# A change to a kernel

A Trainium2 kernel in raw Bass. Each change is traced through the code before it is run; then its result is given, and at the end why.

## The inputs

From the reference program:

~~~python
D_MODEL = 1024
BATCH = 1
SEQ = 512
DEPTH = 1
GDN_HEADS = 4
GDN_HEAD_DIM = 128
GDN_WIDTH = GDN_HEADS * GDN_HEAD_DIM
CONV_WIDTH = 4
CHUNK = 64
SWA_HEADS = 8
SWA_HEAD_DIM = 64
SWA_WIDTH = SWA_HEADS * SWA_HEAD_DIM
DILATED_CONFIGS = ((128, 1), (512, 4), (2048, 16))
BAND_BLOCK = 128
MIX_WIDTH = GDN_WIDTH + SWA_WIDTH
IN_SIZES = (3 * GDN_WIDTH, GDN_WIDTH, GDN_HEADS, GDN_HEADS, SWA_WIDTH, SWA_WIDTH, SWA_WIDTH)
IN_COLS = sum(IN_SIZES)
IN_SPLITS = tuple(int(c) for c in np.cumsum(IN_SIZES)[:-1])
D_FF = 2816
FFN_CONV_WIDTH = 3
RMS_EPS = 1e-6
L2_EPS = 1e-6
SSM_GROUP = 16
SSM_STATE = 64
SSM_WIDTH = D_MODEL // 2
SSM_GROUPS = SSM_WIDTH // SSM_GROUP
HEAD_DIM = 64
N_HEADS = D_MODEL // HEAD_DIM
N_KV = N_HEADS // 4
HPG = N_HEADS // N_KV
ATTN_WIDTH = N_HEADS * HEAD_DIM
KV_WIDTH = N_KV * HEAD_DIM
CMP_BLOCK = 32
CMP_STRIDE = 16
CMP_HIDDEN = 4 * HEAD_DIM
SLC_BLOCK = 64
SLC_TOPK = 16
WINDOW = 512
Q_CHUNK = 64
FORCED_SCORE = 1e4
N_GROUPS = 4
EPS = 1e-6
def setup_inputs(seed=0):
    out = dict(first_inputs(seed))
    for name, value in second_inputs(seed + 1).items():
        if name != "x":
            out[name + "_2"] = value
    return out
def setup_inputs(seed=0):
    import zlib
    import numpy as np
    out = dict(_drawn_inputs(seed))
    spreads = {}
    factors = {'ln1': 2.932,
     'gdn_norm': 5.278,
     'ln2': 3.687,
     'ada_b_2': 3.891,
     'norm1_g_2': 8.0,
     'ssm_lam_re_2': 8.0,
     'ssm_lam_im_2': 5.3,
     'ssm_log_dt_2': 5.835,
     'ssm_b_re_2': 7.019,
     'ssm_b_im_2': 7.405,
     'ssm_c_re_2': 8.0,
     'ssm_c_im_2': 7.351,
     'nsa_cmp_pos_2': 8.0,
     'norm2_g_2': 3.656,
     'moe_b_group_2': 8.0,
     'moe_b_expert_2': 8.0,
     'final_g_2': 2.786}
    for name, (base, spread) in spreads.items():
        noise = np.random.default_rng([zlib.crc32(name.encode()), seed]).standard_normal(out[name].shape)
        drawn = base * np.exp(spread * noise) if base else spread * noise
        out[name] = __import__('jax').numpy.asarray(drawn.astype(out[name].dtype))
    for name, factor in factors.items():
        out[name] = (out[name] * factor).astype(out[name].dtype)
    return out
~~~

## The kernel

This version passes the check below. Parts that the changes do not touch are left out, as marked.

~~~python
import itertools
import math
from contextlib import ExitStack
from dataclasses import dataclass
import numpy as np
import concourse.bass as bass
from concourse import mybir
F32 = mybir.dt.float32
ALU = mybir.AluOpType
ACT = mybir.ActivationFunctionType
AX = mybir.AxisListType.X
NEG = -1e30
# ... lines 13 to 25 left out
    at, n = {}, 0
    for name, *shape in items:
        w = int(np.prod(shape))
        at[name] = (n, shape)
# ... lines 30 to 42 left out
    same = (i[:, None] // 64) == (i[None, :] // 64)
# ... lines 44 to 50 left out
        row, col = half[None, :64], half[:, None]
# ... lines 52 to 81 left out
    def up(self, name, *key, by=1):
        self.n[name] = self.n.get(name, 0) + by
        self.value[(name, *key)] = self.n[name]
        return self.sem(name), by
    def at(self, name, *key):
        return self.sem(name), 1 if self.counted is None else self.counted[0][(name, *key)]
    def bank_now(self, *key):
        return self.ps[:, self.place[key], :]
    def bank(self, *key):
        return self.ps[:, 0 if self.counted is None else self.counted[1][key], :]
# ... lines 92 to 103 left out
        self.next = {}
    def take(self, key, *until, hold=False, among=tuple(range(8))):
        turn = self.next.get(among, 0)
        while among[turn] in self.held:
            turn = (turn + 1) % len(among)
        b = among[turn]
        self.next[among] = (turn + 1) % len(among)
        for sig in self.out[b]:
            self.pe.wait_ge(*self.s.at(*sig))
        self.out[b] = until
        self.s.place[key] = b
        if hold:
            self.held.add(b)
        return self.ps[:, b, :]
    def drop(self, key):
        self.held.discard(self.s.place[key])
class Memory:
    def __init__(self, nc, ctx):
        self.nc, self.ctx, self.n = nc, ctx, 0
        self.A = ctx.enter_context(nc.sbuf_tensor("arena", [128, BASE], F32))
        self.PS = ctx.enter_context(nc.psum_tensor("banks", [128, 8, 512], F32))
# ... lines 125 to 131 left out
        hx, units = self.upper(upper, "hx", [128, 2, 8, 512], F32R), self.upper(upper, "units", [128, 4, 2, 512], F32R)
        self.hx = {"in": hx}
        self.units = {"in": units}
# ... lines 135 to 168 left out
        self.rows = self.upper(upper, "rows", [128, 2, 2, 1024], F32R)[:, :, :, :]
# ... lines 170 to 175 left out
    def at(self, o, *shape):
        n = math.prod(shape)
        if o < BASE:
            assert o + n <= BASE, (o, n)
            ap = self.A[:, o:o + n]
        else:
            ap = self.plain[:, o - self.plain_at:o - self.plain_at + n]
        if len(shape) == 2:
            ap = ap.rearrange("p (a b) -> p a b", a=shape[0])
        elif len(shape) == 3:
            ap = ap.rearrange("p (a b c) -> p a b c", a=shape[0], b=shape[1])
        return ap
# ... lines 188 to 195 left out
    def common(self):
        self.cst, self.col = self.new(CONST_N), self.new(COLS_N)
        def part(base, at, name):
# ... lines 199 to 206 left out
        self.C = {n: part(self.col, COLS_AT, n) for n, *_ in COLS_ITEMS}
        self.ident, self.ones = self.K["ident"], self.K["ones"]
# ... lines 209 to 212 left out
        self.sums = self.rs_tmp[:, 8:24].rearrange("p (h n) -> p h n", h=2)
# ... lines 214 to 224 left out
        self.ba_tmp = self.new(512)
        self.bb = self.new(128)
# ... lines 227 to 234 left out
        more = self.new(4, 512)
        more = [more[:, i, :] for i in range(2)]
# ... lines 237 to 240 left out
        self.swa_P = [self.at(self.swa_scr + 512 * i, 512) for i in range(4)] + self.swa_more[0:2] + more
        self.swa_T = [self.at(self.swa_scr + 2048 + 512 * i, 512) for i in range(3)] + self.swa_more[2:]
# ... lines 243 to 251 left out
        self.Y, self.osq, self.U = self.qt[:, :, 0:256], self.qt, self.kt
# ... lines 253 to 264 left out
        self.S, self.vn, self.Sd = [self.X_all[:, i, :] for i in range(2)], self.X_all[:, 2, :], self.X_all[:, 3, :]
# ... lines 266 to 299 left out
        self.ng_tmp = self.at(o_grow + 256, 512)
# ... lines 301 to 406 left out
H4 = [slice(128 * h, 128 * h + 128) for h in range(4)]
# ... lines 408 to 441 left out
SWA = Turns(*[turn for h in (0, 2) for turn in (
# ... lines 443 to 463 left out
class Plan:
    def __init__(self, m, I):
# ... lines 466 to 494 left out
        self.turn = 2
        for n in range(2):
            self.load(f"w_out2{n}", I["w_out2"][n])
        for i in range(NEXP):
            self.load(f"moe{i}", I["moe_gu"][i])
        r = lambda name: m.ring[self.ring[name][0]]
        for c in range(7):
            self.add(Chunk(f"w_in{c}", f"w_in{c}", w8(r(f"w_in{c}")), 8, "in", c in (3, 6)))
        self.narrow("wba", "in")
        for n in range(2):
            self.add(Chunk(f"w_out{n}", f"w_out{n}", w8(r(f"w_out{n}")), 8, "mid", True, m.yT))
        for c in range(11):
            self.add(Chunk(f"gu{c}", f"gu{c}", w8(r(f"gu{c}")), 8, "mid", False, lo="VG"))
        for n in range(2):
            for i, kn in enumerate((8, 8, 6)):
                w = r(f"down{n}{i}")[:, 0:kn * 512].rearrange("p (k n) -> p k n", k=kn)
# ... lines 511 to 514 left out
        self.narrow("wng", "mid")
# ... lines 516 to 548 left out
    def narrow(self, name, part):
        u = self.units_of(part)
        self.unit[name] = u
        self.step_of[part, u] = ("narrow", name)
    def eviction(self, c, i):
# ... lines 554 to 558 left out
        if n == "w_in4":
            return (("gemm_act", "qb", i),)
        if n == "w_in5":
            return (("gemm_dve", "kb", i),)
        if n == "w_in6":
# ... lines 564 to 578 left out
            return ((("gemm_act", "gemm_dve")[i % 2], "u2", i),)
        if n == "glu":
            return (("gemm_act", "glu", i),)
        if n in ("w2_6", "w2_7", "w2_8", "w2_9"):
            return (("gemm_act", "sg", n, i),)
# ... lines 584 to 589 stand in the diff
    func = a.activation
    def copy(dst, src, scale=1.0):
        return func(dst, src, ACT.Copy, scale=scale)
    def fence(i):
        a.drain().then_inc(*up("fence_act", i))
        a.wait_ge(*at("fence_pe", i))
        a.wait_ge(*at("fence_dve", i))
        a.wait_ge(*at("fence_pool", i))
# ... lines 598 to 600 left out
    def hi_of(c, k, kind, src):
        u = p.unit[c.name, k, kind]
        if not isinstance(u, tuple) and u >= 4:
            a.wait_ge(*at("gemm_pe", *p.step_of[c.part, u - 4]))
        copy(p.halves(m, c.part, u)[0], src).then_inc(*up("gemm_act", "hi", c.part, u))
# ... lines 606 to 618 left out
    def units(name, *ks):
# ... lines 620 to 622 left out
    def first_gemm(name, n, dst, x, r, hx_hi, ahead=3):
# ... lines 624 to 626 left out
        for t in (2, 3):
            copy(dst[:, t, 0:512], x[:, t, 0:512], r[:, t:t + 1]).then_inc(*up("norm_act", "scaled", n, 0, t))
        for f in range(8):
            hx_hi(f)
            if f == 0 and not ahead:
                begin(name)
            if f + ahead < 8:
                units(name, f + ahead)
    def gemm(name, before=None, between=None):
        c = p.chunks[name]
        begin(name)
        for k in range(c.kn):
            if name == "w_out21":
                a.wait_ge(*at("gemm_dve", "gained", k))
            hi_of(c, k, "w", c.w[:, k, :])
            if name.startswith("w_out2"):
                a.wait_ge(*at("gemm_pool", "mT", k // 4, k % 4))
            if c.act is not None:
                hi_of(c, k, "a", c.act[:, k, :])
            for i in ITEMS[6 if name == "down00" else c.kn].get(k, ()):
                if before:
                    item(before, i)
            if between:
                between(k)
    def narrow(name, n, w, part):
# ... lines 652 to 658 stand in the diff
        if name in GU:
            f = 2 * int(name[2:]) + i % 2
            if i < 2:
                a.wait_ge(*at("gemm_pe", "step", name, c.kn - 1))
                if f >= 2:
                    a.wait_ge(*at("gemm_dve", "fconv", f - 2, 2))
                copy(m.fpad[f % 2][:, 2:514], b).then_inc(*up("gemm_act", "fpad", f))
# ... lines 666 to 671 left out
        a.wait_ge(*at("gemm_pe", "step", name, c.kn - 1))
        if name in ("w_in0", "w_in1", "w_in2"):
# ... lines 674 to 676 left out
            copy(m.cpad[f % 2][:, 3:515], b).then_inc(*up("gemm_act", "pad", f))
# ... lines 678 to 683 left out
        elif name == "w_in4":
            copy(m.qbT[:, i, :], b).then_inc(*up("gemm_act", "qb", i))
        elif name == "w_in6":
            copy(m.vb[:, i, :], b).then_inc(*up("gemm_act", "vb", i))
        elif name in ("w2_0", "w2_1"):
            if i % 2 == 0:
                f = 4 * int(name[-1]) + i
                copy(m.qT[:, f, :], b).then_inc(*up("gemm_act", "q2", f))
        elif name == "w2_2":
            dst = (m.kc2, m.vc2)[i // 2]
            for half in range(2):
                copy(dst[0:64, 2 * (i % 2) + half, :], b[H64[half], :]).then_inc(*up("gemm_act", "kvc", i))
        elif name == "w2_4":
            copy(m.vsw[:, i, :], b).then_inc(*up("gemm_act", "vsw", i))
        elif name == "w2_5":
            if i % 2 == 0:
                copy(m.uT[:, i, :], b).then_inc(*up("gemm_act", "u2", i))
# ... lines 701 to 710 left out
    def attention(kind, turns, P, T, st, dst):
        nu = turns.nu
        for i in range(nu + TAIL):
            j = i - 3
            if 0 <= j < nu:
                for e, piece in turns.of(j):
                    q = slice(piece.col, piece.col + piece.n)
                    a.wait_ge(*at(kind + "_dve", "min", j, piece.col))
                    func(P[j % 8][:, q], P[j % 8][:, q], ACT.Exp, bias=st[:, 0, e:e + 1], scale=-1.0,
                         accum_out=st[:, 1, e:e + 1]).then_inc(*up(kind + "_act", "exp", j))
            j = i - 8
            if 0 <= j < nu and copier(kind, j) == kind + "_act":
                n = sum(piece.n for piece in turns.pieces[j // 2])
                a.wait_ge(*at(kind + "_pe", "pt", j))
                if j >= 4:
                    a.wait_ge(*at(kind + "_pe", "pv", (j - 4) | 1))
                copy(T[j % 4][:, 0:n], s.bank(kind, "pt", j)[:, 0:n]).then_inc(*up(kind + "_act", "pt", j))
            j = i - 11
            if 0 <= j < nu and j % 2:
                for h in turns.closes[j // 2]:
                    a.wait_ge(*at(kind + "_pe", "pv", j))
                    copy(dst[:, h, :], s.bank(kind, "o", h)).then_inc(*up(kind + "_act", "T", h))
            yield
    TWOPI, QUARTER = 6.283185, 1.5707963
    def ssm_dt():
        func(m.prm[:, 0, :], C["ldt"], ACT.Exp).then_inc(*up("ssm_act", "dt"))
# ... lines 737 to 750 left out
    def ssm():
        for f in range(4):
            for step in range(28):
# ... lines 754 to 762 left out
                if step == 5:
                    a.wait_ge(*at("ssm_pe", "uG", f))
                    copy(m.uG.rearrange("p g n -> p (g n)"), s.bank("ssm", "uG", f)).then_inc(*up("ssm_act", "uG", f))
# ... lines 766 to 770 left out
                if step == 11:
                    a.wait_ge(*at("ssm_pe", "v", f))
                    copy(m.vS, s.bank("ssm", "v", f)).then_inc(*up("ssm_act", "v", f))
# ... lines 774 to 781 left out
                if step in (23, 25):
                    h = step // 2 - 11
                    a.wait_ge(*at("ssm_pe", "y", f))
                    copy(m.Yt[0:64, :, 4 * h:4 * h + 4, :].rearrange("p j g o -> p g j o"),
                         s.bank("ssm", "y", f)[H64[h], :].rearrange("p (g j o) -> p g j o", g=4, j=8)
                         ).then_inc(*up("ssm_act", "y", f, h))
    def row_of(key, half):
        a.wait_ge(*at("row_pe", key, half))
        copy(m.grow[:, 512 * half:512 * half + 512], s.bank("row", key, half)).then_inc(*up("row_act", key, half))
    def router_T(h, t):
        a.wait_ge(*at("rx_pe", "xt", h, t))
        copy(m.x4T[h][t], s.bank("rx", h, t)).then_inc(*up("rx_act", "xt", h, t))
# ... lines 794 to 799 left out
    for t in (0, 2):
        a.wait_ge(*at(f"x_in{t}"))
        func(m.junk0[t // 2], m.x0[:, t, :], ACT.Square, accum_out=m.ss[:, t:t + 1]).then_inc(*up("norm_act", "sq", "ln1", t))
    root("ln1", m.r4, m.rs_tmp[:, 0:4])
    a.wait_ge(*at("dma_ln"))
    def hx_hi(f):
        a.wait_ge(*at("norm_pe", "xt", "ln1", f))
        copy(m.hx["in"][:, 0, f, :], s.bank("hx", "ln1", f), C["ln1"][:, f:f + 1]).then_inc(*up("norm_act", "hi", "ln1", f))
    first_gemm("w_in0", "ln1", m.x0, m.x0, m.r4, hx_hi, 0)
    a.dma_start(m.col[:, 80:], I["cols"][:, 80:]).then_inc(*up("dma_col", by=16))
    a.dma_start(m.cst[:, 256:], I["consts"][:, 256:]).then_inc(*up("dma_cst", by=16))
    for c, name in enumerate(WIN):
        if c:
# ... lines 813 to 819 stand in the diff
    G3 = lambda i: g[:, i, :].rearrange("p (t h) -> p t h", t=4)
    def gdn_front():
        ch = Chain(a, s, "gdn_act")
        lb = m.lgt.rearrange("p (t c) -> p t c", t=4)
        a.wait_ge(*at("gdn_dve", "absx"))
        func(G3(0), lb[:, :, 0:4], ACT.Exp, scale=-1.0).then_inc(*up("gdn_act", "expb"))
        ch(func(G3(11), G3(11), ACT.Exp, scale=-1.0))
        func(m.al, C["alog"], ACT.Exp).then_inc(*up("gdn_act", "alog"))
        func(G3(11), G3(11), ACT.Ln, bias=1.0).then_inc(*up("gdn_act", "softplus"))
        for i in range(43):
            yield
            if i == 6:
                a.wait_ge(*at("gdn_dve", "gdiff"))
                func(m.dl.rearrange("p a h -> p (a h)"), s.bank("gdn", "g")[:, 32:64],
                     ACT.Exp).then_inc(*up("gdn_act", "dl"))
                func(g[:, 5, :], g[:, 5, :], ACT.Exp).then_inc(*up("gdn_act", "egl"))
                func(g[:, 3, :], g[:, 2, :], ACT.Exp).then_inc(*up("gdn_act", "eg"))
            t, n = GDN_TURN.get(i - 1, (0, 0))
            if n == 2:
                a.wait_ge(*at("gdn_pe", "qkv", t, 2))
                a.wait_ge(*at("gdn_dve", "beta"))
                for h in range(4):
                    copy(m.Vb[:, t, H4[h]], s.bank("gdn", "qkv", t, 2)[:, H4[h]],
                         g[:, 0, 4 * t + h:4 * t + h + 1]).then_inc(*up("gdn_act", "qkv", t, 2))
            if i == 41:
                root("gqk", m.g[:, 6:8, :].rearrange("p a b -> p (a b)"), m.rs_tmp[:, 0:32])
    run(attention("swa", SWA, m.swa_P, m.swa_T, m.swa_st, m.yT[:, 4:8, :]), (gdn_front(), FRONT_PACE))
    fence(1)
    for t in range(4):
        for n, dst in enumerate((m.KT, m.BT, m.QT, m.DT)):
            a.wait_ge(*at("gdn_pe", "op", t, n))
            copy(dst[:, t, :], s.bank("gdn", "op", t, n)).then_inc(*up("gdn_act", "op", t, n))
    def first_X(t):
        a.wait_ge(*at("gdn_pe", "X", t))
        copy(m.X[:, t, :], s.bank("gdn", "X", t)[:, 0:256]).then_inc(*up("gdn_act", "X", t))
# ... lines 855 to 863 left out
    for lv in range(5):
        for t in range(4):
# ... lines 866 to 868 left out
            copy(m.Y[:, t, :], s.bank("gdn", "Y", lv, t)[:, 0:256]).then_inc(*up("gdn_act", "Y", lv, t))
    for t in range(4):
        a.wait_ge(*at("gdn_pe", "U", t))
        copy(m.U[:, t, :], s.bank("gdn", "U", t)).then_inc(*up("gdn_act", "U", t))
    func(m.rs_tmp[:, 63:64], ones1, ACT.Sqrt)
    for c in range(8):
        t, rows, other = c // 2, H64[c % 2], H64[1 - c % 2]
        if 0 < c < 7:
            for h, q in enumerate(H4):
                a.wait_ge(*at("gdn_dve", "S", c, h // 2))
                copy(m.Sd[:, q], m.S[c % 2][:, q], m.dl[:, c, h:h + 1]).then_inc(*up("gdn_act", "Sd", c, h // 2))
# ... lines 880 to 882 left out
        copy(m.O[rows, t, :], s.bank("gdn", "o", c)[other, :]).then_inc(*up("gdn_act", "O", c))
# ... lines 884 to 889 left out
    for f in range(4):
        a.wait_ge(*at("gdn_pe", "yT", f))
        copy(m.yT[:, f, 0:384], s.bank("gdn", "yT", f)[:, 0:384], C["gdn"][:, 0:1]).then_inc(*up("gdn_act", "yT", f))
    a.wait_ge(*at("gdn_pe", "yL", 0))
    copy(m.yT[:, 0:2, 384:512], s.bank("gdn", "yL", 0)[:, 0:256].rearrange("p (f k) -> p f k", f=2),
         C["gdn"][:, 0:1]).then_inc(*up("gdn_act", "yL", 0))
# ... lines 896 to 910 left out
    def hx_hi(f):
        a.wait_ge(*at("norm_pe", "xt", "ln2", f))
        copy(m.hx["mid"][:, 0, f, :], s.bank("hx", "ln2", f), C["ln2"][:, f:f + 1]).then_inc(*up("norm_act", "hi", "ln2", f))
# ... lines 914 to 939 left out
    def hx_hi(f):
        a.wait_ge(*at("norm_dve", "copied", "n1", f))
        copy(m.hx["mid"][:, 0, f, :], m.hx_tmp1[f % 4]).then_inc(*up("norm_act", "hi", "n1", f))
    first_gemm("w2_0", "n1", m.x, m.xl, m.r8, hx_hi)
    for c, name in enumerate(W2):
        def between(k):
            if c == 1 and k in (0, 1, 6, 7):
                t = k % 4 if k < 2 else k - 4
                xt = m.xl[:, t, :]
                copy(xt, xt, m.r4[:, t:t + 1]).then_inc(*up("norm_act", "xb", t))
            if c == 3 and k in (0, 3, 6):
                (ssm_dt, ssm_mag, ssm_sin)[k // 3]()
        if c:
            gemm(name, W2[c - 1], between)
# ... lines 954 to 956 left out
        if c == 4:
            a.wait_ge(*at("dma_xb"))
    narrow("wng", 48, C["wng"], "mid")
    a.wait_ge(*at("gemm_dve", "lo", "mid", p.unit["w2_4", 7, "w"]))
# ... lines 961 to 966 stand in the diff
             ACT.Sigmoid).then_inc(*up("gemm_act", "rows", "wng"))
    def cmp_hidden(kv):
        for hh in range(2):
            a.wait_ge(*at("cmp_pe", "h", kv, hh))
# ... lines 971 to 977 left out
    def cmp_pt(t):
        a.wait_ge(*at("cmp_pe", "pt", t))
        copy(m.cpT[:, :, H4[t]], hv(s.bank("cmp", "pt", t))).then_inc(*up("cmp_act", "pt", t))
# ... lines 981 to 1028 left out
    for t in range(4):
        copy(m.xs5[:, t, :], m.x4[:, t, :], m.r4[:, t:t + 1]).then_inc(*up("norm_act", "scaled", "n2", t))
# ... lines 1031 to 1047 left out
    def more_hidden(d):
# ... lines 1049 to 1051 left out
        copy(fl2(m.aTd), s.bank("moe", "aTd", d)[:, 0:256]).then_inc(*up("moe_act", "aTd", d))
# ... lines 1053 to 1072 left out
    for b, n in enumerate(LATE):
        for half in range(2):
            q = slice(512 * half, 512 * half + 512)
            a.wait_ge(*at("moe_dve", "yo", n, half))
            copy(m.rows[:, b, 0, q], m.yo[n % 4][:, q]).then_inc(*up("fin_act", "hi", b, half))
# ... lines 1078 to 1088 left out
    copy(m.x4[:, 0, :], m.x4[:, 0, :], m.r4[:, 0:1]).then_inc(*up("fin_act", "out", 0))
def dve_program(nc, m, s, p):
    v, at, up = nc.vector, s.at, s.up
    K, C, ident, ones = m.K, m.C, m.ident, m.ones
    tt, ts, stt = v.tensor_tensor, v.tensor_scalar, v.scalar_tensor_tensor
    SUB, ADD, MUL = ALU.subtract, ALU.add, ALU.mult
    RND, INV2PI = 12582912.0, 0.15915494309189535
    def fence(i):
        v.drain().then_inc(*up("fence_dve", i))
        v.wait_ge(*at("fence_pe", i))
        v.wait_ge(*at("fence_act", i))
        v.wait_ge(*at("fence_pool", i))
# ... lines 1101 to 1113 left out
    def first_lo(name, n, part, scale, ahead):
        H = m.hx[part]
        for f in range(8):
            v.wait_ge(*at("norm_act", "hi", n, f))
            stt(H[:, 1, f, :], s.bank("hx", n, f), scale[:, f:f + 1], H[:, 0, f, :].bitcast(F32), MUL,
                SUB).then_inc(*up("norm_dve", "lo", n, f))
            units(name, f + ahead)
    def scale_halves(n, dst, x, r):
        for h, t in ((0, 0), (0, 1), (1, 0), (1, 1), (1, 2), (1, 3)):
            q = slice(512 * h, 512 * h + 512)
            ts(dst[:, t, q], x[:, t, q], r[:, t:t + 1], None, MUL).then_inc(*up("norm_dve", "scaled", n, h, t))
    def units(name, *ks):
        c = p.chunks[name]
        for k in ks:
            if k < 8 and c.lo[k % 2] == "V":
                lo_of(c, k, "w", c.w[:, k, :])
    def lo_of(c, k, kind, src):
        u = p.unit[c.name, k, kind]
        v.wait_ge(*at("gemm_act", "hi", c.part, u))
        hi, lo = p.halves(m, c.part, u)
        tt(lo, src, hi.bitcast(F32), SUB).then_inc(*up("gemm_dve", "lo", c.part, u))
    def gemm(name, before=None, between=None):
        c = p.chunks[name]
        for k in range(c.kn):
            if c.lo[k % 2] == "V":
                lo_of(c, k, "w", c.w[:, k, :])
            if c.act is not None:
                lo_of(c, k, "a", c.act[:, k, :])
            for i in ITEMS[6 if name == "down00" else c.kn].get(k, ()):
                if before:
                    item(before, i)
            if between:
                between(k)
    def narrow_lo(name, n, w, part):
# ... lines 1148 to 1155 stand in the diff
    def item(name, i):
        c = p.chunks[name]
        b = s.bank(c.acc, i)
        done = ("gemm_pe", "tile", name, i) if name in LAST else ("gemm_pe", "step", name, c.kn - 1)
        if name in GU:
            f = 2 * int(name[2:]) + i % 2
            acc, pad = m.facc[f % 2], m.fpad[f % 2]
            if i < 2:
                v.wait_ge(*at("gemm_act", "fpad", f))
                for j in range(3):
                    wj = C["fconv"][:, j, f:f + 1]
# ... lines 1167 to 1192 left out
            v.tensor_copy(dst[:, i, :], b).then_inc(*up("gemm_dve", key, i))
# ... lines 1194 to 1206 left out
                v.tensor_copy(m.qT[:, f, :], b).then_inc(*up("gemm_dve", "q2", f))
# ... lines 1208 to 1216 left out
                v.tensor_copy(m.uT[:, i, :], b).then_inc(*up("gemm_dve", "u2", i))
# ... lines 1218 to 1232 left out
    def attention(kind, turns, table, P, T, st):
        nu = turns.nu
        for i in range(nu + TAIL):
            j = i - 1
            if 0 <= j < nu:
                v.wait_ge(*at(kind + "_pe", "qk", j))
                if j >= 8:
                    v.wait_ge(*at(kind + "_pe", "pt", j - 8))
                if kind == "nsa" and j == 4:
                    v.wait_ge(*at("cmp_pe", "h", 0, 1))
                b = s.bank(kind, "qk", j)
                for e, piece in turns.of(j):
                    n, q = piece.n, slice(piece.col, piece.col + piece.n)
                    v.tensor_tensor_reduce(P[j % 8][:, q], b[:, q], table(piece, j)[:, 512 - n:512], -0.125, 3e38, ADD, ALU.min,
                                           st[:, 0, e:e + 1]).then_inc(*up(kind + "_dve", "min", j, piece.col))
            j = i - 4
            if 0 <= j < nu and j % 2:
                q = turns.stats(j // 2)
                v.wait_ge(*at(kind + "_act", "exp", j))
                v.reciprocal(st[:, 2, q], st[:, 1, q]).then_inc(*up(kind + "_dve", "rd", j))
            j = i - 8
            if 0 <= j < nu and copier(kind, j) == kind + "_dve":
                n = sum(piece.n for piece in turns.pieces[j // 2])
                v.wait_ge(*at(kind + "_pe", "pt", j))
                if j >= 4:
                    v.wait_ge(*at(kind + "_pe", "pv", (j - 4) | 1))
                v.tensor_copy(T[j % 4][:, 0:n], s.bank(kind, "pt", j)[:, 0:n]).then_inc(*up(kind + "_dve", "pt", j))
            yield
# ... lines 1261 to 1333 left out
    def ssm():
# ... lines 1335 to 1339 left out
        for f in range(4):
# ... lines 1341 to 1346 left out
            for step in range(28):
# ... lines 1348 to 1388 left out
                if step == 27:
                    v.wait_ge(*at("ssm_pe", "out", f))
                    u = m.uT[:, f, :].rearrange("p (c j) -> p c j", j=8)
                    stt(u, u, C["dskip"][:, f:f + 1], s.bank("ssm", "out", f).rearrange("p (j c) -> p c j", j=8), MUL,
                        ADD).then_inc(*up("ssm_dve", "out", f))
    def row_of(key, cols, diag, half):
        tt(diag[:, 512 * half:512 * half + 512].rearrange("p (f n) -> p f n", f=4), bc(ident.unsqueeze(1), 4, 128),
           bc(cols[:, 4 * half:4 * half + 4].unsqueeze(2), 4, 128), MUL).then_inc(*up("row_dve", key, half))
    for i in range(2):
        ins = v.memset(m.cpad[i][:, 0:3], 0.0)
    ins.then_inc(*up("norm_dve", "pads"))
    for t in (1, 3):
        v.wait_ge(*at(f"x_in{t}"))
        v.tensor_tensor_reduce(m.junk0[2 + t // 2], m.x0[:, t, :], m.x0[:, t, :], 1.0, 0.0, MUL, ADD,
                               m.ss[:, t:t + 1]).then_inc(*up("norm_dve", "sq", "ln1", t))
    v.wait_ge(*at("norm_dve", "sq", "ln1", 3))
    v.wait_ge(*at("norm_act", "sq", "ln1", 2))
    rstd("ln1", m.r4, m.ss, 1024.0)
    scale_halves("ln1", m.x0, m.x0, m.r4)
    v.wait_ge(*at("dma_ln"))
    first_lo("w_in0", "ln1", "in", C["ln1"], 0)
    v.wait_ge(*at("norm_dve", "pads"))
    for c, name in enumerate(WIN):
        def between(k):
            if c == 3 and k == 0:
                v.wait_ge(*at("dma_cst"))
            if c >= 3 and k in (0, 6):
                swa_table(2 * c - 6 + k // 6)
        if c:
            gemm(name, WIN[c - 1], between)
    v.wait_ge(*at("dma_col"))
    narrow_lo("wba", 8, C["wba"], "in")
    narrow_out("wba", 8, m.ba_tmp)
    v.wait_ge(*at("gemm_pe", "rows", "wba"))
    v.tensor_copy(m.bb[:, 0:32], s.bank("rows", "wba")[:, 0:32]).then_inc(*up("gemm_dve", "rows", "wba"))
    fence(0)
    g = m.g
    G3 = lambda i: g[:, i, :].rearrange("p (t h) -> p t h", t=4)
    def gdn_front():
        ch = Chain(v, s, "gdn_dve")
        lb = m.lgt.rearrange("p (t c) -> p t c", t=4)
        w1, w2 = G3(10), G3(11)
        v.wait_ge(*at("gemm_dve", "rows", "wba"))
        ch(tt(w1, lb[:, :, 4:8], bc(C["dtb"].unsqueeze(1), 4, 4), ADD))
# ... lines 1433 to 1501 left out
    for lv in range(5):
        for t in range(4):
            if lv < 4:
                v.wait_ge(*at("gdn_pe", "dX", lv, t))
                tt(m.X[:, t, :], m.X[:, t, :], s.bank("gdn", "dX", lv, t)[:, 0:256], SUB).then_inc(*up("gdn_dve", "Xn", lv, t))
            v.wait_ge(*at("gdn_pe", "dXT", lv, t))
            tt(m.XT[:, t, :], m.XT[:, t, :], s.bank("gdn", "dXT", lv, t)[:, 0:256], SUB).then_inc(*up("gdn_dve", "XT", lv, t))
    v.wait_ge(*at("gdn_pe", "Y", 4, 3))
    for t in range(4):
        for c, rows in enumerate(H64):
# ... lines 1512 to 1514 left out
    two = [slice(0, 256), slice(256, 512)]
    for c in range(8):
        t, rows = c // 2, H64[c % 2]
        v.wait_ge(*at("gdn_act", "U", t))
        for half, q in enumerate(two):
            if c:
                v.wait_ge(*at("gdn_pe", "ws", c, half))
                tt(m.vn[rows, q], s.bank("gdn", "ws", c, half)[rows, q], m.U[rows, t, q], ADD).then_inc(*up("gdn_dve", "vn", c, half))
# ... lines 1523 to 1541 left out
        ins = stt(m.O[:, 3, q], m.O[:, 3, q], g[:, 1, 12 + h:13 + h], m.z[:, 3, q], MUL, MUL)
    ins.then_inc(*up("gdn_dve", "on", 3))
    v.wait_ge(*at("gdn_pe", "yL", 1))
    ts(m.yT[:, 2:4, 384:512], s.bank("gdn", "yL", 1)[:, 0:256].rearrange("p (f k) -> p f k", f=2),
       C["gdn"][:, 0:1], None, MUL).then_inc(*up("gdn_dve", "yL", 1))
# ... lines 1547 to 1560 left out
        ins = v.memset(m.fpad[i][:, 0:2], 0.0)
# ... lines 1562 to 1570 left out
        v.tensor_tensor_reduce(w, w, m.crow, 1.0, 0.0, MUL, ADD, m.mod[:, f:f + 1]).then_inc(*up("gemm_dve", "ada", c, i))
# ... lines 1572 to 1582 left out
    for c, name in enumerate(DOWN):
        def between(k):
# ... lines 1585 to 1588 left out
            if c == 5 and k == 3:
                v.wait_ge(*at("gemm_dve", "ada", 11, 3))
                tt(m.mod, m.mod, C["adab"], ADD).then_inc(*up("gemm_dve", "mod"))
            if c == 5 and k == 4:
                v.wait_ge(*at("gemm_dve", "mod"))
                stt(m.sc1, m.mod[:, 8:16], 1.0, C["n1"], ADD, MUL)
                stt(m.sc2, m.mod[:, 32:40], 1.0, C["n2"], ADD, MUL).then_inc(*up("norm_dve", "sc"))
# ... lines 1596 to 1620 left out
    for f in range(8):
        v.wait_ge(*at("norm_act", "hi", "n1", f))
        tt(m.hx["mid"][:, 1, f, :], m.hx_tmp1[f % 4], m.hx["mid"][:, 0, f, :].bitcast(F32),
           SUB).then_inc(*up("norm_dve", "lo", "n1", f))
        units("w2_0", f + 2)
        copied(f + 2)
    v.wait_ge(*at("gemm_pe", "step", "w2_0", 7))
    v.memset(m.kc2[64:128, :, 511:512], 0.0)
    v.memset(m.vc2[64:128, :, 511:512], 0.0).then_inc(*up("cmp_dve", "ends"))
    def windows(kv, parts):
        src = (m.kc2, m.vc2)[kv]
        for i in parts:
            view = bass.AP(src.tensor, src.offset + 8 * i, [list(src.ap[0]), [2, 4], [512, 4], [16, 31]])
            tt(m.win[kv][:, 4 * i:4 * i + 4, :].rearrange("p l (g n) -> p l g n", g=4), view,
               bc(C["pos"][:, kv, 4 * i:4 * i + 4].unsqueeze(2).unsqueeze(3), 4, 4, 31), ADD).then_inc(*up("cmp_dve", "win", kv, i))
# ... lines 1636 to 1681 left out
    def cmp_shares(t):
        dn, cp = m.cst_[:, t, 1, :], m.cp[t % 2]
        v.wait_ge(*at("cmp_act", "exp", t))
        v.wait_ge(*at("gemm_act", "rows", "wng"))
# ... lines 1686 to 1709 left out
    tt(m.wr_b, C["wr"], bc(m.mod[:, 24:32].unsqueeze(2), 8, 36), MUL).then_inc(*up("row_dve", "wr_b"))
    tt(C["wr"], C["wr"], bc(m.sc2.unsqueeze(2), 8, 36), MUL).then_inc(*up("rx_dve", "wr"))
    for c, name in enumerate(MERGE):
        gemm(name, MERGE[c - 1] if c else None)
        if c == 0:
            v.wait_ge(*at("row_pe", "wr_c"))
            tt(m.wr_c, s.bank("wr_c")[:, 0:36], C["rb"], ADD).then_inc(*up("row_dve", "wr_c"))
# ... lines 1717 to 1771 left out
    def rows_late(key, i, b):
# ... lines 1773 to 1781 left out
        for half in range(2):
            q = slice(512 * half, 512 * half + 512)
            v.wait_ge(*at("fin_act", "hi", b, half))
            tt(m.rows[:, b, 1, q], m.yo[n % 4][:, q], m.rows[:, b, 0, q].bitcast(F32), SUB).then_inc(*up("late_dve", "lo", b, half))
# ... lines 1786 to 1841 left out
def dve_route(v, m, s):
    at, up, K = s.at, s.up, m.K
    tt, ts, stt = v.tensor_tensor, v.tensor_scalar, v.scalar_tensor_tensor
    SUB, ADD, MUL = ALU.subtract, ALU.add, ALU.mult
# ... lines 1846 to 1919 left out
def pool_program(nc, m, s, p, I):
    g, at, up = nc.gpsimd, s.at, s.up
    K = m.K
    tt, ts = g.tensor_tensor, g.tensor_scalar
    SUB, ADD, MUL = ALU.subtract, ALU.add, ALU.mult
    def fence(i):
        g.drain().then_inc(*up("fence_pool", i))
        g.wait_ge(*at("fence_pe", i))
        g.wait_ge(*at("fence_act", i))
        g.wait_ge(*at("fence_dve", i))
    fill = Chain(g, s, "fill_pool")
    def gemm(name):
        c = p.chunks[name]
        U = m.units[c.part]
        for k in range(1, c.kn, 2):
            u = p.unit[name, k, "w"]
            g.wait_ge(*at("gemm_act", "hi", c.part, u))
            tt(U[:, u % 4, 1, :], c.w[:, k, :], U[:, u % 4, 0, :].bitcast(F32),
               SUB).then_inc(*up("gemm_pool", "lo", c.part, u))
    def attention(kind, turns, P, st, gate):
        for j in range(turns.nu):
            g.wait_ge(*at(kind + "_dve", "rd", j | 1))
            for e, piece in turns.of(j):
                q = slice(piece.col, piece.col + piece.n)
                share = gate(piece, j)
                ts(P[j % 8][:, q], P[j % 8][:, q], st[:, 2, e:e + 1], share, MUL,
                   MUL if share is not None else ALU.bypass).then_inc(*up(kind + "_pool", "scaled", j))
# ... lines 1947 to 1980 left out
    g.wait_ge(*at("gemm_act", "rows", "wng"))
# ... lines 1982 to 1988 left out
    g.wait_ge(*at("gemm_pe", "step", "w_out21", 7 - LASTK))
# ... lines 1990 to 1993 left out
        ins = g.memset(ap, 0.0)
# ... lines 1995 to 2068 left out
WIN = [f"w_in{c}" for c in range(7)]
# ... lines 2070 to 2073 left out
def pe_program(nc, m, s, p):
    pe, at, up = nc.tensor, s.at, s.up
    K, C, ident, ones = m.K, m.C, m.ident, m.ones
    banks = Banks(pe, s, m.PS)
    take, drop = banks.take, banks.drop
    def tp(o, i, rows=128):
        return pe.transpose(o, i, ident[0:rows, 0:rows])
    def group(o, pairs):
        n = len(pairs)
        for k, (l, r) in enumerate(pairs):
            ins = pe.matmul(o, l, r, start=(k == 0), stop=(k == n - 1))
        return ins
    fill_at = itertools.count()
    def fill(n, among=tuple(range(8))):
        b = take(("fill", next(fill_at)), among=among)
        for _ in range(n):
            pe.matmul(b[:, 0:256], ones, m.cst[:, 0:256], start=True, stop=True)
    def fence(i, filled=0):
        pe.drain().then_inc(*up("fence_pe", i))
        if filled:
            fill(filled)
        pe.wait_ge(*at("fence_act", i))
        pe.wait_ge(*at("fence_dve", i))
        pe.wait_ge(*at("fence_pool", i))
    def hx_tile(n, src, f, copied, among=tuple(range(8))):
        if f == 0:
            pe.wait_ge(*at("norm_dve", "scaled", n, 0, 1))
            pe.wait_ge(*at("norm_act", "scaled", n, 0, 3))
        if f == 4:
            pe.wait_ge(*at("norm_dve", "scaled", n, 1, 3))
        b = take(("hx", n, f), ("norm_dve", "copied" if copied else "lo", n, f), among=among)
        for t in range(4):
            ins = tp(b[:, H4[t]], src[:, t, H128(f)])
        ins.then_inc(*up("norm_pe", "xt", n, f))
    def first_gemm(name, n, src, copied, part="mid"):
        hx_tile(n, src, 0, copied)
        hx_tile(n, src, 1, copied)
        def ahead(k):
            if k + 2 < 8:
                hx_tile(n, src, k + 2, copied, tuple(b for b in range(8) if b not in banks.held))
        gemm(name, (n, part), ahead)
    def wait_hx(n, k):
        pe.wait_ge(*at("norm_dve", "lo", n, k))
    def gemm(name, hx=None, ahead=None, after=None):
        c = p.chunks[name]
        if c.first:
# ... lines 2120 to 2122 left out
        def operands(k):
            wu = p.unit[name, k, "w"]
            wh, wl = p.halves(m, c.part, wu)
            pe.wait_ge(*at("gemm_pool" if c.lo[k % 2] == "G" else "gemm_dve", "lo", c.part, wu))
# ... lines 2127 to 2129 left out
            else:
                au = p.unit[name, k, "a"]
                pe.wait_ge(*at("gemm_dve", "lo", c.part, au))
# ... lines 2133 to 2140 left out
        for k in range(whole):
            if ahead:
                ahead(k)
# ... lines 2144 to 2146 left out
            ins.then_inc(*up("gemm_pe", "step", name, k))
        if whole < c.kn:
            if ahead:
                for k in range(whole, c.kn):
                    ahead(k)
            ops = [operands(k) for k in range(whole, c.kn)]
            for i in range(4):
                for k in range(whole, c.kn):
                    ins = products(i, k, *ops[k - whole])
                ins.then_inc(*up("gemm_pe", "tile", name, i))
                if i == 3:
                    for k in range(whole, c.kn):
                        up("gemm_pe", "step", name, k, by=0)
                if after:
                    after(i)
        if c.last:
            for i in range(4):
                drop((c.acc, i))
# ... lines 2165 to 2185 stand in the diff
        nu = turns.nu
        for i in range(nu + TAIL):
            if i < nu and i % 2 == 0:
                made = turns.pieces[i // 2]
                bs = [take((kind, "qk", i + half), (kind + "_dve", "min", i + half, made[-1].col), among=Q) for half in range(2)]
                for piece in made:
                    q, k, _ = operands(piece)
                    for half, rows in enumerate(H64):
                        ins = pe.matmul(bs[half][:, piece.col:piece.col + piece.n], q[rows, H4[piece.tile]], k[rows, 0:piece.n],
# ... lines 2195 to 2200 left out
            if 0 <= j < nu:
                b = take((kind, "pt", j), (copier(kind, j), "pt", j), among=ON_PT)
                pe.wait_ge(*at(kind + "_pool", "scaled", j))
                for r in range(sum(piece.n for piece in turns.pieces[j // 2]) // 128):
                    ins = tp(b[:, H4[r]], P[j % 8][:, H4[r]])
# ... lines 2206 to 2227 left out
    def ssm():
        def bank(key, *until):
            return take(("ssm", *key), until, among=(7,))
        pe.wait_ge(*at("gemm_act", "u2", 2))
        pe.wait_ge(*at("gemm_dve", "u2", 3))
        for f in range(4):
            uj = m.uT[:, f, :].rearrange("p (c j) -> p j c", j=8)
            for step in range(28):
# ... lines 2236 to 2275 left out
                if step == 22:
                    b = bank(("y", f), "ssm_act", "y", f, 1)
                    pe.wait_ge(*at("ssm_dve", "H", f))
# ... lines 2279 to 2293 left out
    def gdn_front():
        for i in range(42):
            yield
            if i == 4:
                b = take(("gdn", "g"), ("gdn_dve", "gcopy"), ("gdn_act", "dl"), among=(7,))
                pe.wait_ge(*at("gdn_dve", "gm"))
                pe.matmul(b[:, 0:16], K["triU"], m.g[:, 1, :], start=True, stop=True)
                pe.matmul(b[:, 16:32], K["blk"], m.g[:, 1, :], start=True, stop=True)
                pe.matmul(b[:, 32:64], ones, m.gm.rearrange("p t c h -> p (t c h)"), start=True,
                          stop=True).then_inc(*up("gdn_pe", "g"))
            if i in GDN_TURN:
                t, n = GDN_TURN[i]
                b = take(("gdn", "qkv", t, n), ("gdn_act" if n == 2 else "gdn_dve", "qkv", t, n), among=(7,))
                for h in range(4):
                    ins = tp(b[:, H4[h]], m.cT[:, 4 * n + h, H4[t]])
                ins.then_inc(*up("gdn_pe", "qkv", t, n))
# ... lines 2310 to 2320 left out
    def first_X(t):
        b = take(("gdn", "X", t), ("gdn_act", "X", t))
        pe.wait_ge(*at("gdn_dve", "XT0", t))
        for q in Q4:
            for rows in H64:
                ins = pe.matmul(b[rows, q], m.XT[rows, t, q], ident[rows, rows], start=True, stop=True)
# ... lines 2327 to 2334 left out
    def swa_operands(piece):
        h = piece.pair
        return m.qbT[:, h, :], m.kbT[:, h, :], [values(m.vb, 2 * h + i) for i in range(2)]
    def nsa_operands(piece):
        h, br = piece.pair, piece.br
        return m.qT[:, h, :], m.kTs[:, 2 * br + h // 4, :], [values(m.vsw, 4 * br + 2 * (h // 4) + i) for i in range(2)]
    pe.wait_ge(*at("dma_id"))
    first_gemm("w_in0", "ln1", m.x0, False, "in")
    for name in WIN[1:]:
        gemm(name, ("ln1", "in"))
    narrow("wba", 8, ("ln1", "in"))
    narrow_rows("wba", 8, m.ba_tmp)
    fence(0)
    run(attention("swa", SWA, swa_operands, m.swa_P, m.swa_T, (0, 1, 2), (3, 4), (5, 6)), (gdn_front(), FRONT_PACE))
    fence(1, 14)
    for t in range(4):
        for n in range(4):
            b = take(("gdn", "op", t, n), ("gdn_act", "op", t, n))
            pe.wait_ge(*at("gdn_pool" if n == 3 else "gdn_dve", "op", t, n))
            for h in range(4):
                ins = tp(b[:, H4[h]], m.gtmp[(4 * t + n) % 8][:, h, :])
            ins.then_inc(*up("gdn_pe", "op", t, n))
    for t in range(4):
        b = take(("gdn", "decay", t), ("gdn_act", "E", t))
        pe.wait_ge(*at("gdn_dve", "R", t))
        for rows in H64:
            pe.matmul(b[rows, 0:256], ones[rows, 0:64], m.Y[rows, t, :], start=True, stop=False)
            ins = pe.matmul(hv(b[rows, 0:256]), ident[rows, rows], K["tneg"][rows].unsqueeze(1).to_broadcast([64, 4, 64]),
# ... lines 2363 to 2366 left out
        ins = scores(b, m.BT, t)
        ins.then_inc(*up("gdn_pe", "kk", t))
        b = take(("gdn", "kq", t), ("gdn_dve", "PT", t))
        ins = scores(b, m.QT, t)
# ... lines 2371 to 2395 left out
    for t in range(4):
# ... lines 2397 to 2401 left out
        ins.then_inc(*up("gdn_pe", "U", t))
# ... lines 2403 to 2407 left out
    for c in range(8):
        t, o = c // 2, 64 * (c % 2)
        rows, other = H64[c % 2], H64[1 - c % 2]
        sc = [slice(128 * h + o, 128 * h + o + 64) for h in range(4)]
        S, vn = m.S[c % 2], m.vn if c else m.U[:, 0, :]
        pe.wait_ge(*at("gdn_dve", "W", t, c % 2))
        pe.wait_ge(*at("gdn_act", "U", t))
# ... lines 2415 to 2524 left out
        for half, rows in enumerate(H64):
# ... lines 2526 to 2537 left out
    group(b[:, 0:36], [(ones, m.wr_b[:, f, :]) for f in range(8)]).then_inc(*up("row_pe", "wr_c"))
# ... lines 2539 to 2557 left out
    def ahead(k):
        if k >= 6:
            router(0, k - 6, "rx_act")
        if k >= 4:
            router_T(0, k - 4, "rx_act")
    engine = ("rx_act", "rx_dve", "rx_act", "rx_dve")
# ... lines 2564 to 2575 left out
        ins = router(1, t, engine[t])
# ... lines 2577 to 2588 left out
        ins = pe.matmul(b[:, 128:160], m.ones64R, m.mks[:, t, :], start=False, stop=t == 3)
# ... lines 2590 to 2595 left out
        ins = pe.matmul(b[:, 0:2 * NBLK], m.ohi[:, n // 4, n % 4, :], m.ohb[:, n, :], start=n == 0, stop=n == 7)
# ... lines 2597 to 2671 left out
    def late(b, n):
# ... lines 2673 to 2675 left out
        pe.wait_ge(*at("fin_act", "hi", b, half))
        pe.matmul(out[n], m.at_tok[:, b, t, :], m.rows[:, b, 0, q], start=b == 0, stop=False)
        pe.wait_ge(*at("late_dve", "lo", b, half))
# ... lines 2679 to 2692 left out
FRONT_PACE = (0, 3, 2)
SSM_PACE = (SSM_FROM, 14, 9)
CMP_PACE = (0, 1, 1)
def run(main, *sides):
    turn, live = 0, [(main, 0, 1, 1), *((part, *pace) for part, pace in sides)]
    while live:
        for thread in tuple(live):
            part, begins, num, den = thread
            n = turn - begins
            for _ in range((n + 1) * num // den - n * num // den if n >= 0 else 0):
                if next(part, part) is part:
                    live.remove(thread)
                    break
        turn += 1
def sp_program(nc, m, s, p, I, out):
    sp, at, up = nc.sync, s.at, s.up
    before = {}
    def fence(i):
        sp.wait_ge(*at("fence_pe", i))
        sp.wait_ge(*at("fence_act", i))
        sp.wait_ge(*at("fence_dve", i))
        sp.wait_ge(*at("fence_pool", i))
    def read(name):
# ... lines 2716 to 2721 left out
        else:
            c = p.chunks["ssm_wo1" if name == "ssm_wo" else name]
            for k in (c.kn - 2, c.kn - 1):
                u = p.unit[c.name, k, "w"]
                sp.wait_ge(*at("gemm_pool" if c.lo[k % 2] == "G" else "gemm_dve", "lo", c.part, u))
# ... lines 2727 to 2730 left out
        before[slot] = name
# ... lines 2732 to 2748 left out
    for name in p.ring:
# ... lines 2750 to 2759 left out
        if name.startswith("moe"):
            e = int(name[3:])
            if e == 0:
                sp.wait_ge(*at("gemm_dve", "lo", "late", p.unit["nsa_wo1", 7, "a"]))
# ... lines 2764 to 2831 left out
        "ln1": tiles(f("ln1")[0]), "ln2": tiles(f("ln2")[0]), "n1": tiles(f("norm1_g_2")[0]),
# ... lines 2833 to 2870 left out
        I = {n[3:]: nc.dram_tensor(n, a.shape, F32, kind="ExternalInput").ap() for n, a in arrays.items()}
# ... lines 2872 to 2877 left out
~~~

## The check

Each version is built for the chip and then run in the instruction-level simulator with its race detector on. The run must end, and the outputs must be finite and agree with the reference within bounds. A version can fail by a data race, a semaphore race, a deadlock, NaN or inf, wrong values, a read of memory that it has not written, or a refusal by the build. The simulator fills memory that was never written with NaN and refuses most reads of bytes that still belong to an earlier tile. The race detector takes semaphore waits and drains, with what follows from them, as order. Queue order serves between TensorE's matmuls and transposes, except in the row-tile case below; on another engine it does not order a compute instruction's write after an earlier compute instruction's read, whatever the distance. It also counts as data races, when nothing orders them, two engines on one PSUM bank and 32-partition quadrant, reads included; two matmuls from different row tiles of one tiling mode into one bank and quadrant; and two Pool instructions in which different Q7 cores both read or both write the same 16 partitions, the cores being counted from each operand's start partition. A wait on an engine's compute instruction covers its earlier compute instructions. Most reads of SBUF or PSUM bytes last written under another tensor's name are refused, padding included.

## Change 1, to the kernel above

~~~diff
--- before.py
+++ after.py
@@ -584,6 +584,8 @@
         if n.startswith("nsa_wo"):
             return (("gemm_dve", "ma", int(n[-1]), i),)
         return (("gemm_dve", "ms", int(n[-1]), i),)
+def both(units, u):
+    return units[:, u].rearrange("p h (k n) -> p (h k) n", k=4)
 def act_program(nc, m, s, p, I):
     a, at, up = nc.scalar, s.at, s.up
     K, C = m.K, m.C
@@ -652,7 +654,10 @@
         u = p.unit[name]
         if u >= 4:
             a.wait_ge(*at("gemm_pe", *p.step_of[part, u - 4]))
-        copy(m.units[part][:, u % 4, 0, 0:8 * n], w.rearrange("p k n -> p (k n)")).then_inc(*up("gemm_act", "nhi", name))
+        copy(both(m.units[part], u % 4)[:, :, 0:n], w).then_inc(*up("gemm_act", "nhi", name))
+    def narrow_out(name, n, tmp):
+        a.wait_ge(*at("gemm_pe", "narrow", name))
+        copy(tmp[64:64 + n, :], s.bank("narrow", name)[64:64 + n, :]).then_inc(*up("gemm_act", "narrow", name))
     def item(name, i):
         c = p.chunks[name]
         b = s.bank(c.acc, i)
@@ -813,7 +818,10 @@
             gemm(name, WIN[c - 1])
     a.wait_ge(*at("dma_col"))
     narrow("wba", 8, C["wba"], "in")
-    for i in range(4):
+    for i in range(2):
+        item("w_in6", i)
+    narrow_out("wba", 8, m.ba_tmp)
+    for i in range(2, 4):
         item("w_in6", i)
     fence(0)
     g = m.g
@@ -961,6 +969,7 @@
     a.dma_start(m.sb.rearrange("p a g i -> p (a g i)"), I["ssm_bc"]).then_inc(*up("dma_ssm", by=16))
     for i in range(4):
         item("w2_5", i)
+    narrow_out("wng", 48, m.ng_tmp)
     def cmp_gates():
         a.wait_ge(*at("gemm_pe", "rows", "wng"))
         func(m.gates.rearrange("p a b -> p (a b)"), s.bank("rows", "wng")[:, 0:192],
@@ -1148,8 +1157,7 @@
         u = p.unit[name] % 4
         U = m.units[part]
         v.wait_ge(*at("gemm_act", "nhi", name))
-        tt(U[:, u, 1, 0:8 * n], w.rearrange("p k n -> p (k n)"), U[:, u, 0, 0:8 * n].bitcast(F32),
-           SUB).then_inc(*up("gemm_dve", "nlo", name))
+        tt(both(U, u)[:, :, 64:64 + n], w, both(U, u)[:, :, 0:n].bitcast(F32), SUB).then_inc(*up("gemm_dve", "nlo", name))
     def narrow_out(name, n, tmp):
         v.wait_ge(*at("gemm_pe", "narrow", name))
         v.tensor_copy(tmp[0:n, :], s.bank("narrow", name)[0:n, :]).then_inc(*up("gemm_dve", "narrow", name))
@@ -2165,21 +2173,23 @@
     def narrow(name, n, hx):
         U, u = m.units[p_part[name]], p.unit[name] % 4
         H = m.hx[hx[1]]
-        hi, lo = U[:, u, 0, 0:8 * n], U[:, u, 1, 0:8 * n]
-        b = take(("narrow", name), ("gemm_dve", "narrow", name))
+        w = both(U, u)
+        b = take(("narrow", name), ("gemm_dve", "narrow", name), ("gemm_act", "narrow", name))
         pe.wait_ge(*at("gemm_dve", "nlo", name))
         for k in range(8):
-            q = slice(n * k, n * k + n)
             wait_hx(hx[0], k)
-            pe.matmul(b[0:n, :], hi[:, q], H[:, 0, k, :], start=k == 0, stop=False)
-            pe.matmul(b[0:n, :], hi[:, q], H[:, 1, k, :], start=False, stop=False)
-            ins = pe.matmul(b[0:n, :], lo[:, q], H[:, 0, k, :], start=False, stop=k == 7)
+            if k:
+                pe.matmul(b[0:n, :], w[:, k, 0:n], H[:, 1, k, :], start=False, stop=False)
+            ins = pe.matmul(b[0:64 + n, :], w[:, k, 0:64 + n], H[:, 0, k, :], start=k == 0, stop=k == 7)
+            if k == 0:
+                pe.matmul(b[0:n, :], w[:, k, 0:n], H[:, 1, k, :], start=False, stop=False)
         ins.then_inc(*up("gemm_pe", "narrow", name))
     def narrow_rows(name, n, tmp):
         b = take(("rows", name), (("gemm_act" if name == "wng" else "gemm_dve"), "rows", name))
         pe.wait_ge(*at("gemm_dve", "narrow", name))
+        pe.wait_ge(*at("gemm_act", "narrow", name))
         for t in range(4):
-            ins = tp(b[:, n * t:n * t + n], tmp[0:n, 128 * t:128 * t + 128], n)
+            ins = group(b[:, n * t:n * t + n], [(tmp[o:o + n, H4[t]], ident[o:o + n, o:o + n]) for o in (0, 64)])
         ins.then_inc(*up("gemm_pe", "rows", name))
     p_part = {"wba": "in", "wng": "mid"}
     def attention(kind, turns, operands, P, T, Q, ON_PT, O, last=None):
~~~

### Trace

1. The diff, hunk by hunk.
 - `both(units, u)`: views slot `u` (`[128, 2, 512]`) as `[128, 8, 128]`.
 - ACT `narrow`: the high parts now go to columns `0:n` of the eight 128-wide blocks. A new ACT `narrow_out` copies PSUM partitions `64:64+n` to `tmp[64:64+n]` and increments `gemm_act`.
 - ACT order: `w_in6` items 0 and 1, then `narrow_out("wba", ...)`, then items 2 and 3. `narrow_out("wng", ...)` follows the `w2_5` items.
 - DVE `narrow_lo`: the low parts go to columns `64:64+n` of each block.
 - PE `narrow`: one wide matmul of `64+n` columns and one narrow matmul per `k`. The bank's release now has two signals.
 - PE `narrow_rows`: one more wait. Each transpose becomes a `group` of two matmuls, at partitions 0 and 64, into `b[:, n*t:n*t+n]`.

2. Layout. Units are `[128, 4, 2, 512]`. `h` steps 512 and `k` steps 128, so `(h k)` is one step of 128 with 8 entries. For `wba` (n = 8), block 0 holds high at 0..7 and low at 64..71. For `wng` (n = 48), high is at 0..47 and low at 64..111, inside 128. The source `w` was rearranged from `p k n`, so `[128, 8, n]` matches the destination. These shapes agree.

3. Does ACT now overwrite bytes still in use? Blocks 4..7 lie in half 1, which ACT did not write before for a narrow unit. ACT waits on `p.step_of[part, u - 4]`, the PE step that read the slot's previous unit. PE had waited on that unit's low half ("gemm_pool" or "gemm_dve"), so the earlier writer is ordered too. The narrow unit is the last of its part (`in` for `wba`, `mid` for `wng`), so no next unit takes the slot; its increment sits on the last PE matmul, after PE's `nlo` wait. The reuse of the slot closes.

4. Are block columns n..63 read without being written? The wide matmul reads `w[:, k, 0:64+n]`; for n = 8, columns 8..63 come from neither new write. The narrow unit follows the chunks of its part (`w_in0`..`w_in6` before `wba`), so the slot was filled under the same tensor by the earlier unit's halves, with finite weights. Their products land on PSUM partitions n..63, which neither copy reads: DVE takes `[0:n]`, ACT takes `[64:64+n]`. For `wng` the order of the `mid` units is partly left out, but its `u >= 4` wait shows the same use. No unwritten read shows.

5. Accumulation in `narrow`. Trip k = 0: the wide matmul has `start=True` on 0..71, then the narrow one adds high times `H[:, 1]` on 0..7. Trip k = 3: narrow adds, then wide adds. Trip k = 7: narrow, then wide with `stop=True`, and `ins` is that wide one, so the increment is on the last matmul. The Trainium skill's PSUM page says that `first_mm` clears bits over the quadrants written; only the first matmul has it. Partitions 0..n-1 get high·Hhi + high·Hlo, and partitions 64.. get low·Hhi. The sum of the two is the old product. All these operands start at partition 0 with K = 128, one row position, so queue order holds.

6. Do ACT and DVE collide reading the narrow bank? With n = 8 DVE reads quadrant 0 and ACT quadrant 2. With n = 48 DVE reads quadrants 0 and 1, ACT 2 and 3. They are disjoint. The `take` now lists both signals, so the next user of the bank waits for both readers. This closes.

7. Deadlock at `wba`? ACT blocks in `narrow_out` before it has evicted `w_in6` items 2 and 3. If PE's `take(("narrow", ...))` wanted one of those banks, PE and ACT would wait on each other. Chunks take four banks at a time in rotation, so after `w_in6` the rotation reaches the four that `w_in5` had. Those are released by `gemm_dve` "kb", which DVE issues during `w_in6`. DVE's `narrow_lo` needs only `nhi`, issued before. PE's `narrow_rows` then waits for both copies, which depend on PE's finished `narrow`. No cycle appears.

8. `tmp` rows 64.. are new bytes. `ba_tmp` comes from `self.new(512)`, and all 128 partitions exist. `ng_tmp` lies at `o_grow + 256`; who else uses its upper partitions then is left out. ACT writes after `gemm_pe` "narrow", and PE had waited on DVE and, through `nhi`, on ACT. The printed lines show no fault.

9. `narrow_rows`. The old line was one transpose per `t`, with operands at partitions 0..n-1. The new line is
 `group(b[:, n * t:n * t + n], [(tmp[o:o + n, H4[t]], ident[o:o + n, o:o + n]) for o in (0, 64)])`.
 For `wba`, t = 0: the first matmul has lhsT `tmp[0:8, 0:128]`, rhs `ident[0:8, 0:8]` and output `b[:, 0:8]` on all 128 partitions, `start=True`. The second has lhsT `tmp[64:72, 0:128]`, rhs `ident[64:72, 64:72]` and the same output, `start=False, stop=True`. The arithmetic is right: the transposed high row plus the transposed low row.
 Which row tile does each use? The Trainium skill says that the row position of a tile comes from where the operands start in SBUF. That gives row 0 and row 64, with the same K = 8 and the same 128 output partitions, and hence one tiling mode. For `wng` K = 48, again rows 0 and 64 in one mode.

10. Is anything between them? `group` issues the two back to back with no semaphore, and only the last `ins` of the loop over `t` increments `("rows", name)`. The output bank and all four quadrants are the same. The Trainium skill's PSUM page says that different row tiles may not access one PSUM bank at the same time, that software must order them, and that such writes raise the collision or give wrong sums. Queue order does not serve across row tiles. The pair repeats at t = 1 (`b[:, 8:16]`), t = 2 (`b[:, 16:24]`) and t = 3 (`b[:, 24:32]`), and each group's second matmul also meets the next group's first. The kernel's other half-partition matmuls keep clear of this: `first_X` writes `b[rows, q]`, different quadrants, and the attention scores use `bs[half]`, different banks. No such separation exists here.

11. Weighing. Steps 2 to 8 leave no printed fault. Step 9's pair is unordered on every schedule, first at `wba`, t = 0, before `fence(0)`. Values would be right if the matmuls ran in order, so the expected failure is the detector's report of two row tiles writing one bank and quadrant: a data race.

Verdict before the run: it fails with a data race (chance of passing: 6 in 100).

### Result

The version failed with a data race.

~~~text
PsumBankConflict: PSUM bank conflict (core 0): PE WRITE(banks) and the earlier PE WRITE(banks) both use PSUM bank 7, partitions 0-31, and nothing orders them: the earlier instruction is PE instruction #721 and engine PE is only synchronized with PE instructions through #720. PSUM collision: two Tensor Engine matmuls from different row tiles (stationary operands at SBUF partitions 0 and 64, tiling mode 32x128) write the same PSUM bank quadrant (partitions 0-127 and 0-127) without ordering. The PE array runs different row tiles of one tiling mode concurrently; on trn2 this is NRT error 1004 (PSUM_COLLISION) at 4 or more fp32 columns per matmul and silently wrong sums at 1-2 columns.
Prior Instruction I-8095 :  PE Matmult wait:S[gemm_act]>=92 out=[dt.float32@banks_set+3584:[[4096, 128], [1, 8]]] in=[dt.float32@arena_set+16384:[[40856, 8], [1, 8]], dt.float32@arena_set+39281:[[40856, 8], [1, 128]]] start_tensor_calc=True stop_tensor_calc=False tile_size=(32, 128) tile_position=(0, 0) 
Current Instruction I-8096 :  PE Matmult out=[dt.float32@banks_set+3584:[[4096, 128], [1, 8]]] in=[dt.float32@arena_set+2631232:[[40856, 8], [1, 8]], dt.float32@arena_set+2654065:[[40856, 8], [1, 128]]] start_tensor_calc=False stop_tensor_calc=True tile_size=(32, 128) tile_position=(64, 0) 
~~~

## Trying a fix

Steps 9 and 10 found it: I-8095 and I-8096 are the `wba`, t = 0 pair of `narrow_rows`, at row tiles 0 and 64, both in bank 7. The repair must let all row-0 matmuls complete before any row-64 one, with one `first_mm` for the bank.

~~~diff
--- before.py
+++ after.py
@@ -2189,6 +2189,11 @@
         pe.wait_ge(*at("gemm_dve", "narrow", name))
         pe.wait_ge(*at("gemm_act", "narrow", name))
-        for t in range(4):
-            ins = group(b[:, n * t:n * t + n], [(tmp[o:o + n, H4[t]], ident[o:o + n, o:o + n]) for o in (0, 64)])
+        for o in (0, 64):
+            if o:
+                ins.then_inc(*up("gemm_pe", "high", name))
+                pe.wait_ge(*at("gemm_pe", "high", name))
+            for t in range(4):
+                ins = pe.matmul(b[:, n * t:n * t + n], tmp[o:o + n, H4[t]], ident[o:o + n, o:o + n],
+                                start=o == 0 and t == 0, stop=o == 64)
         ins.then_inc(*up("gemm_pe", "rows", name))
     p_part = {"wba": "in", "wng": "mid"}
~~~

The fourth row-0 matmul signals PE, and the wait before the row-64 pass covers all four, for `wba` and `wng`. Only the first matmul clears the bits: the other row-0 outputs overwrite, and the row-64 outputs add. The signal adds one `gemm_pe` count per call, recomputed by `up` and `at`. The remaining risk is a fault hidden behind the first, likely `ng_tmp`'s upper partitions, whose other users are left out. Chance of passing: 83 in 100.

The patched version stopped with an error in the simulator.

~~~text
RuntimeError: I-8101: start=False matmul into banks outside an open accumulation group in that PSUM bank (none started, already stopped, or the data belongs to another group): missing start=True?
~~~

### A second try, on top of the first

The run shows that the first try's patch fell short: the bank conflict no longer shows, but the patch closed its accumulation group too early. The message refuses I-8101, a `start=False` matmul outside an open group in its bank. `stop=o == 64` marks every row-64 matmul as last. If the first row-0 matmul is still I-8095, the four row-0 matmuls are I-8095 to I-8098, the wait likely takes I-8099, and the row-64 matmuls begin at I-8100. I-8100, t = 0, then closes the group, and I-8101, t = 1, finds none open. The eight matmuls share one start, so they need one stop: on the row-64 matmul at t = 3. A new start per `t` in the second pass would overwrite the high rows.

~~~diff
--- before.py
+++ after.py
@@ -2195,5 +2195,5 @@
             for t in range(4):
                 ins = pe.matmul(b[:, n * t:n * t + n], tmp[o:o + n, H4[t]], ident[o:o + n, o:o + n],
-                                start=o == 0 and t == 0, stop=o == 64)
+                                start=o == 0 and t == 0, stop=o == 64 and t == 3)
         ins.then_inc(*up("gemm_pe", "rows", name))
     p_part = {"wba": "in", "wng": "mid"}
~~~

One group now spans all eight matmuls: it opens at row 0, t = 0 and closes at row 64, t = 3, whose increment releases the reader. The three later row-0 matmuls, also `start=False`, were likely accepted in the last run, so other columns of an open group's bank are allowed. The wait between the passes stays. What remains is a later fault at `wng`, likely over `ng_tmp`'s upper partitions. Chance of passing: 85 in 100.

The patched version passed the check.

The pass confirms that one wait between the passes clears the conflict and that one group may span all eight matmuls, `wng` included; the patched version was not run on a chip. The patch cures the fault and keeps the split of change 1. "must let all row-0 matmuls complete before any row-64 one" is too strong: waits between the passes of each `t`, and between successive `t`, would also do. Each `t` could then have its own start and stop, so "one `first_mm` for the bank" was not a need either: a later start clears bits, not the finished columns.

## Why change 1 failed

The deciding rule is in the check's statement: two matmuls from different row tiles of one tiling mode may not write one bank and quadrant unordered, and TensorE queue order does not serve there. Before the change, `narrow_rows` had one transpose per `t`, all from row position 0.

The second fault came with the first patch. For these matmuls, which write all four quadrants, the simulator accepts a `start=False` one only while an accumulation group is open in its bank, and one with `stop=True` closes it. On hardware `last_mm` has no observable effect, so this second refusal concerns the simulator's bookkeeping of groups.

A chip would be harmed by the first fault: the message gives PSUM_COLLISION (error 1004) at four or more fp32 columns, and here there are eight. This kernel was not run on one.

The trace in hindsight. The forecast was right. Steps 9 and 10 decided it, and both hold. Step 7's bank rotation rested on left-out lines of `gemm`; the reported bank 7 agrees with it, if `narrow` took 6 and the rows 7. Step 10's "The kernel's other half-partition matmuls keep clear of this" also covers left-out matmuls. The first failing run came through the `wba` narrow matmuls and both copies without complaint, which settles steps 4, 6 and 7 for `wba` in the simulator. The patched version ran to the end and passed, so the `wng` side, with `ng_tmp` in step 8, is settled there too.

To carry over. When matmuls take their operands from different start partitions, whether they accumulate or not, work out each one's row tile and its output bank and quadrants: two row tiles of one mode into the same bank and quadrant need a semaphore wait or a drain between them, even on TensorE's one queue. If the passes share one start and all write the same quadrants, give them one stop, on the last matmul.
